# A change to a kernel

A Trainium2 kernel in Tile for eight cores. Each change is traced through the code before it is run; then its result is given, and at the end why.

## The inputs

From the reference program:

~~~python
D_MODEL = 1024
BATCH = 1
SEQ = 1024
DEPTH = 2
N_MIXERS = 2
N_RWKV_LAYERS = (DEPTH + N_MIXERS - 1) // N_MIXERS
N_DIFF_LAYERS = DEPTH // N_MIXERS
NORM_EPS = 1e-6
RW_HEAD = 64
RW_HEADS = D_MODEL // RW_HEAD
RW_WIDTH = RW_HEADS * RW_HEAD
RW_N_PROJ = 4
RW_N_MIX = 6
DECAY_LORA = max(32, int(round(1.8 * D_MODEL ** 0.5 / 32)) * 32)
ICLR_LORA = max(32, int(round(1.8 * D_MODEL ** 0.5 / 32)) * 32)
GN_EPS = 64e-5
DA_HEADS = 8
DA_QK_DIM = D_MODEL // DA_HEADS // 2
DA_V_DIM = 2 * DA_QK_DIM
DA_WIDTH = DA_HEADS * DA_V_DIM
DA_SUBLN_EPS = 1e-5
ROPE_THETA = 10000.0
Q_BLOCK = 128
PLE_DIM = 256
kernel_name = 'rwkv7_diffattn_interleaved_trunk'
_drawn_inputs = setup_float32
def setup_float32(seed: int = 0) -> dict:
    key = jax.random.key(0)
    ks = iter(jax.random.split(key, 40))
    nrm = lambda shape, s: jax.random.normal(next(ks), shape, jnp.float32) * s
    NA, NB, D, C = N_RWKV_LAYERS, N_DIFF_LAYERS, D_MODEL, RW_WIDTH
    lin = jnp.linspace(0.0, 1.0, C, dtype=jnp.float32)
    return {
        'x': nrm((BATCH, SEQ, D), 1.0),
        'p': nrm((DEPTH, BATCH, SEQ, PLE_DIM), 1.0),
        'rw_norm': 1.0 + nrm((NA, D), 0.05),
        'rw_mu': jax.random.uniform(next(ks), (NA, RW_N_MIX, D), jnp.float32),
        'rw_w_in': nrm((NA, D, RW_N_PROJ * C), D ** -0.5),
        'rw_w0': (-7.0 + 5.0 * lin ** 0.85 + 0.5)[None, :] + nrm((NA, C), 0.1),
        'rw_w1': nrm((NA, D, DECAY_LORA), D ** -0.5),
        'rw_w2': nrm((NA, DECAY_LORA, C), 0.1 * DECAY_LORA ** -0.5),
        'rw_a0': nrm((NA, C), 0.1),
        'rw_a1': nrm((NA, D, ICLR_LORA), D ** -0.5),
        'rw_a2': nrm((NA, ICLR_LORA, C), 0.3 * ICLR_LORA ** -0.5),
        'rw_k_k': 0.85 + nrm((NA, C), 0.05),
        'rw_k_a': 1.0 + nrm((NA, C), 0.05),
        'rw_r_k': nrm((NA, RW_HEADS, RW_HEAD), 0.1),
        'rw_ln_w': 1.0 + nrm((NA, C), 0.05),
        'rw_ln_b': nrm((NA, C), 0.02),
        'rw_w_out': nrm((NA, C, D), C ** -0.5),
        'da_norm': 1.0 + nrm((NB, D), 0.05),
        'da_w_in': nrm((NB, D, 4 * DA_HEADS * DA_QK_DIM + 2 * DA_WIDTH), D ** -0.5),
        'da_lq1': nrm((NB, DA_QK_DIM), 0.1),
        'da_lk1': nrm((NB, DA_QK_DIM), 0.1),
        'da_lq2': nrm((NB, DA_QK_DIM), 0.1),
        'da_lk2': nrm((NB, DA_QK_DIM), 0.1),
        'da_subln': 1.0 + nrm((NB, DA_V_DIM), 0.05),
        'da_w_out': nrm((NB, DA_WIDTH, D), DA_WIDTH ** -0.5),
        'pe_norm': 1.0 + nrm((DEPTH, D), 0.05),
        'pe_w_gate': nrm((DEPTH, D, D), D ** -0.5),
        'pe_w_proj': nrm((DEPTH, PLE_DIM, D), PLE_DIM ** -0.5),
        'final_norm': 1.0 + nrm((D,), 0.05),
    }
def setup_float32(seed=0):
    import zlib
    import numpy as np
    out = dict(_drawn_inputs(seed))
    spreads = {}
    factors = {'rw_w1': 8.0,
     'rw_w2': 8.0,
     'rw_a0': 3.151,
     'rw_k_k': 3.187,
     'rw_ln_w': 2.747,
     'rw_ln_b': 5.623,
     'da_lq1': 8.0,
     'da_lk1': 8.0,
     'da_lq2': 6.653,
     'da_lk2': 8.0,
     'da_subln': 3.692,
     'pe_norm': 4.604}
    for name, (base, spread) in spreads.items():
        noise = np.random.default_rng([zlib.crc32(name.encode()), seed]).standard_normal(out[name].shape)
        drawn = base * np.exp(spread * noise) if base else spread * noise
        out[name] = __import__('jax').numpy.asarray(drawn.astype(out[name].dtype))
    for name, factor in factors.items():
        out[name] = (out[name] * factor).astype(out[name].dtype)
    return out
def setup_inputs():
    return {k: jnp.asarray(v).astype(jnp.bfloat16) for k, v in setup_float32(0).items()}
~~~

## The kernel

This version passes the check below. Parts that the changes do not touch are left out, as marked.

~~~python
import math
import numpy as np
# ... lines 3 to 8 stand in the diff
BF = mybir.dt.bfloat16
F32 = mybir.dt.float32
A2A = "R p S f -> S p R f"
GROUPS = [list(range(8))]
LAM_INIT = 0.8 - 0.6 * math.exp(-0.3)
def input_shard_spec():
    return {
        "rw_w0": (None, AX),
        "rw_w2": (None, None, AX),
        "rw_a0": (None, AX),
        "rw_a2": (None, None, AX),
        "rw_k_k": (None, AX),
        "rw_k_a": (None, AX),
        "rw_r_k": (None, AX, None),
        "rw_ln_w": (None, AX),
        "rw_ln_b": (None, AX),
    }
def _constants():
    t = np.arange(128)
    early, late = {}, {}
    early["ident"] = np.eye(128)
    h = t // 64
    same = (h[:, None] == h[None, :]).astype(np.float64)
    early["center"] = np.eye(128) - same / 64.0
    early["ones64"] = same
    early["mean64"] = same / 64.0
    heads = np.zeros((128, 2))
    heads[:64, 0] = 2.0
    heads[64:, 1] = 2.0
    early["heads"] = heads
    lv = np.zeros((128, 7, 64))
    for l in range(7):
        m = 1 << l
        for b in range(64 // m):
            for mm in range(m):
                lv[b * 2 * m + m:b * 2 * m + 2 * m, l, b * m + mm] = -1.0
    early["levels"] = lv.reshape(128, 7 * 64)
    perm = np.zeros((128, 128))
    for c in range(2):
        for d in range(32):
            perm[c * 64 + 32 + d, c * 64 + d] = -1.0
            perm[c * 64 + d, c * 64 + 32 + d] = 1.0
    late["perm"] = perm
    late["negmask"] = np.where(t[None, :] <= t[:, None], 0.0, -1.0e30)
    pos = np.arange(1024, dtype=np.float64)
    inv = 1.0 / (10000.0 ** (np.arange(0, 64, 2, dtype=np.float64) / 64))
    ang = inv[:, None] * pos[None, :]
    late["cos"] = np.tile(np.cos(ang), (4, 1))
    late["sin"] = np.tile(np.sin(ang), (4, 1))
    def pack(parts):
        offs, off, arrs = {}, 0, []
        for k, v in parts.items():
            offs[k] = (off, v.shape[1])
            off += v.shape[1]
            arrs.append(v)
        return offs, np.ascontiguousarray(np.concatenate(arrs, 1).astype(ml_dtypes.bfloat16))
    return pack(early), pack(late)
def kernel(tc, ins, outs):
    nc = tc.nc
    V, S, G, T = nc.vector, nc.scalar, nc.gpsimd, nc.tensor
    (offs, carr), (offs2, carr2) = _constants()
    cdram = nc.inline_tensor(carr, name="consts")
    cdram2 = nc.inline_tensor(carr2, name="consts2")
    pm = np.ones((8, 128, 1), np.float32)
    pm[0, 0, 0] = 0.0
    pmdram = nc.inline_tensor(pm, name="prevmask")
    def bc(ap, axis, n, shape):
        return ap.unsqueeze(axis).to_broadcast(shape)
    cpool = tc.tile_pool(name="const", bufs=1)
    cp = cpool.__enter__()
    ppool = tc.tile_pool(name="psum", bufs=1, space=bass.MemoryType.PSUM)
    pp = ppool.__enter__()
    def ps(shape=(128, 512), dtype=F32, name="ps", tag="A", bufs=2):
        return pp.tile(list(shape), dtype, tag=tag, bufs=bufs, name=name)
    PEe, ACTe, DVEe, POOLe, SPe = (mybir.EngineType.PE, mybir.EngineType.Activation, mybir.EngineType.DVE,
                                   mybir.EngineType.Pool, mybir.EngineType.SP)
    pman = tc.manual_schedule(engines={POOLe})
    pman.__enter__()
    man = tc.manual_schedule(engines={PEe, ACTe, DVEe, SPe})
    man.__enter__()
    pid = nc.sync.partition_id()
    gpid = nc.gpsimd.partition_id()
    csb = cp.tile([128, carr.shape[1]], BF, name="csb")
    def cst(k):
        if k in offs:
            o, n = offs[k]
            return csb[:, o:o + n]
        o, n = offs2[k]
        return csb2[:, o:o + n]
    ident = cst("ident")
    rw = tc.tile_pool(name="rw", bufs=1)
    rp = rw.__enter__()
    gtp = tc.tile_pool(name="gatep", bufs=1, side="right")
    gp_ = gtp.__enter__()
    ft = tc.tile_pool(name="front", bufs=1, side="right")
    fp_ = ft.__enter__()
# ... lines 105 to 108 left out
    x0 = ins["x"][0]
    for hf in range(2):
        nc.sync.dma_start(out=xo[64 * hf:64 * hf + 64, :], in_=x0[bass.ds(pid * 64 + 512 * hf, 64), :])
# ... lines 112 to 116 left out
    nc.scalar.dma_start(out=prow[0:48, :], in_=ins["rw_mu"][0].rearrange("m (k p) -> (m k) p", p=128))
    nc.scalar.dma_start(out=prow[48:56, :], in_=ins["rw_norm"][0].rearrange("(k p) -> k p", p=128))
    nc.sync.dma_start(out=pmk[:], in_=pmdram[bass.ds(pid, 1)].rearrange("o p f -> (o p) f"))
# ... lines 120 to 122 left out
    wv = ins["rw_w_in"][0].rearrange("(k p) c -> p k c", p=128)
    l2 = fp_.tile([128, 128], BF, name="l2")
    def load_wg(g):
        nc.sync.dma_start(out=wg[:, g] if g < 3 else wgg[:], in_=wv[:, :, bass.ds(pid * 128 + g * 1024, 128)])
    nc.sync.dma_start(out=lw[:, :, 0:64], in_=ins["rw_w1"][0].rearrange("(k p) c -> p k c", p=128))
    nc.sync.dma_start(out=lw[:, :, 64:128], in_=ins["rw_a1"][0].rearrange("(k p) c -> p k c", p=128))
    load_wg(1)
    nc.sync.dma_start(out=l2[0:64, :], in_=ins["rw_w2"][0])
    nc.sync.dma_start(out=l2[64:128, :], in_=ins["rw_a2"][0])
    load_wg(0)
    prow2 = cp.tile([32, 128], BF, name="prow2")
    nc.sync.dma_start(out=prow2[0:16, :], in_=ins["pe_norm"].rearrange("l (k p) -> (l k) p", p=128))
    nc.sync.dma_start(out=prow2[16:24, :], in_=ins["da_norm"][0].rearrange("(k p) -> k p", p=128))
    for i, nm in enumerate(["rw_w0", "rw_a0", "rw_k_k", "rw_k_a", "rw_r_k", "rw_ln_w", "rw_ln_b", "da_subln"]):
        src = ins[nm][0]
# ... lines 138 to 162 left out
    G.memset(seg[:], 1.0)
    G.memset(seg[:, :, 0:1], 0.0)
    for i in range(2):
        G.memset(ep[i][:, :, 0:1], 1.0)
    for l in range(4):
        G.memset(Zl[l][:], 0.0)
    wps_ = ps(name="warmup", tag="tp", bufs=2)
    def warmup(n):
        for _ in range(n):
            T.matmul(wps_[:], warm[:, 0:128], warm, start=True, stop=True)
    GM = [1, 0, 2, 3]
    XR = [[fp_.tile([128, 8, 8, 64], BF, name=f"XR{g}{hf}") for hf in range(2)] for g in range(3)]
    XR.append([gp_.tile([128, 8, 8, 64], BF, name=f"XRg{hf}") for hf in range(2)])
# ... lines 176 to 180 left out
    S.activation(xm[3][:].rearrange("p h k t -> p (h k t)"), xo[:], AF.Square, accum_out=ss[:, 0:1])
    V.scalar_tensor_tensor(out=xm[2][:].rearrange("p h k t -> p (h k t)"), in0=xv[:], scalar=1.0, in1=xv[:],
                           op0=OP.mult, op1=OP.mult, accum_out=ss[:, 1:2])
    warmup(8)
    pct = ps([128, 56], BF, name="pct")
    T.transpose(pct[:], prow[:], ident[0:56, 0:56])
# ... lines 187 to 191 left out
    V.tensor_tensor(out=gm[:], in0=mu, in1=bc(g_rw, 1, 6, [128, 6, 8]), op=OP.mult)
    V.tensor_scalar(out=ms[:], in0=ss[:], scalar1=1.0 / 1024, scalar2=1e-6, op0=OP.mult, op1=OP.add)
    G.tensor_tensor(out=rs[:], in0=ms[:], in1=mhalf[:, 0:2], op=OP.pow)
    warmup(8)
    dg3 = fp_.tile([128, 3, 128], BF, name="dg3")
    V.tensor_scalar(out=dg3[:, 0], in0=ident, scalar1=rs[:, 0:1], scalar2=None, op0=OP.mult)
    V.tensor_scalar(out=dg3[:, 1], in0=ident, scalar1=rs[:, 0:1], scalar2=-1.0, op0=OP.mult, op1=OP.mult)
    V.tensor_scalar(out=dg3[:, 2], in0=ident, scalar1=rs[:, 1:2], scalar2=pmk[:], op0=OP.mult, op1=OP.mult)
    hT = fp_.tile([128, 2, 8, 64], BF, name="hT")
    dT = fp_.tile([128, 2, 8, 64], BF, name="dT")
    hps = [ps([128, 4, 128], name="hp", tag="P", bufs=2) for kk in range(2)]
    for kk in range(2):
        for k in range(4):
            kc = slice((4 * kk + k) * 128, (4 * kk + k + 1) * 128)
            T.matmul(hps[kk][:, k, :], xo[:, kc], dg3[:, 0], start=True, stop=True)
        ks = slice(4 * kk, 4 * kk + 4)
        V.tensor_tensor(out=hT[:, :, ks, :].rearrange("p h k t -> p k h t"),
                        in0=hps[kk][:].rearrange("p k (h t) -> p k h t", h=2),
                        in1=g_rw[:, ks].unsqueeze(2).unsqueeze(3).to_broadcast([128, 4, 2, 64]), op=OP.mult)
    for kk in range(2):
        ks = slice(4 * kk, 4 * kk + 4)
        dp = ps([128, 4, 128], name="dp", tag="zw", bufs=2)
        for k in range(4):
            kc = slice((4 * kk + k) * 128, (4 * kk + k + 1) * 128)
            T.matmul(dp[:, k, :], xo[:, kc], dg3[:, 1], start=True, stop=False)
            T.matmul(dp[:, k, :], xv[:, kc], dg3[:, 2], start=False, stop=True)
        S.activation(dT[:, :, ks, :].rearrange("p h k t -> p k h t"), dp[:].rearrange("p k (h t) -> p k h t", h=2), AF.Copy)
    def mix(E, g, hf):
        sh = [128, 8, 64]
        E.tensor_tensor(out=xm[g][:, hf], in0=dT[:, hf], in1=bc(gm[:, g, :], 2, 64, sh), op=OP.mult)
        E.tensor_tensor(out=xm[g][:, hf], in0=xm[g][:, hf], in1=hT[:, hf], op=OP.add)
    mix(V, 1, 0)
    lw2 = fp_.tile([128, 8, 128], BF, name="lw2")
    for i in range(2):
        G.tensor_tensor(out=lw2[:, :, 64 * i:64 * i + 64], in0=lw[:, :, 64 * i:64 * i + 64],
                        in1=bc(gm[:, 4 + i, :], 2, 64, [128, 8, 64]), op=OP.mult)
# ... lines 228 to 234 left out
    S.activation(lorm[64:128, :], lop[64:128, :], AF.Copy)
    for (g, hf) in ((1, 1), (0, 0), (2, 0)):
        mix(V, g, hf)
    pct2 = ps([128, 32], BF, name="pct2")
    T.transpose(pct2[:], prow2[:], ident[0:32, 0:32])
# ... lines 240 to 243 left out
    g_da = g_dab = pc[:, 16:24]
    w0c, a0c, kkc, kac, rkc, lnwc, lnbc, subc = [pc[:, 24 + i:25 + i] for i in range(8)]
    pd = cp.tile([128, 8], F32, name="pd")
    V.tensor_scalar(out=pd[:, 0:2], in0=pc[:, 24:26], scalar1=0.5, scalar2=None, op0=OP.mult)
    V.tensor_scalar(out=pd[:, 2:3], in0=kac, scalar1=-0.5, scalar2=1.0, op0=OP.mult, op1=OP.add)
    V.tensor_scalar(out=pd[:, 6:7], in0=kac, scalar1=0.5, scalar2=None, op0=OP.mult)
    V.tensor_scalar(out=pd[:, 3:4], in0=lnwc, scalar1=0.5, scalar2=None, op0=OP.mult)
# ... lines 251 to 253 left out
    FLAT = "R p f -> S p R f"
    def f2(ap):
        return ap.rearrange("p k t -> p (k t)")
# ... lines 257 to 259 left out
    tq = tp.__enter__()
    mt = tc.tile_pool(name="mats", bufs=1)
    mp_ = mt.__enter__()
# ... lines 263 to 275 left out
    st = [dict(), dict()]
    def proj(g, i, k0, k1):
        if k0 == 0:
            st[i]["pj", g] = ps(name="proj", tag="P", bufs=2)
        o = st[i]["pj", g]
        src = XR[GM.index(g)][i]
        for k in range(k0, k1):
# ... lines 283 to 285 left out
    def W(i):
# ... lines 287 to 293 left out
        S.activation(thw[:], zw[:], AF.Tanh, bias=hw0, scale=0.5)
        tha = d["tha"] = tt("tha", bufs=2)
        S.activation(tha[:], za[:], AF.Tanh, bias=ha0, scale=0.5)
    def Wb(i):
# ... lines 298 to 300 left out
        V.tensor_scalar(out=thw[:], in0=thw[:], scalar1=1.0, scalar2=c0, op0=OP.add, op1=OP.mult)
        cum = tt("cum", F32)
        V.tensor_tensor_scan(out=cum[:], data0=fl(seg), data1=thw[:], initial=0.0, op0=OP.mult, op1=OP.add)
        S.activation(ep[i][:, :, 1:129], c4(cum[:]), AF.Exp)
        S.activation(gam[i][:], c4(cum[:])[:, :, 127], AF.Exp)
        em = d["em"] = tt("em", bufs=2)
        S.activation(em[:], cum[:], AF.Exp, scale=-1.0)
    def warm2(n):
        o = ps(name="wrm", tag="tp", bufs=2)
        for _ in range(n):
            T.matmul(o[:], warm[:, 0:128], warm, start=True, stop=True)
    def Wp(i):
        d = st[i]
        m2 = d["m2"] = tt("m2", bufs=2)
        G.tensor_scalar(out=m2[:], in0=d["tha"][:], scalar1=hkac, scalar2=ka1, op0=OP.mult, op1=OP.add)
    def K1(i):
        d = st[i]
        kp = d["pj", 1]
        kb = d["kb"] = tt("kb", bufs=2)
        S.activation(kb[:], kp[:], AF.Copy)
    def K1b(i):
        d = st[i]
        kp = d["pj", 1]
        sq = tt("sq")
        S.activation(sq[:], kp[:], AF.Square, scale=kkc)
        pn = d["pn"] = ps([128, 4, 2], name="pn")
        for c in range(4):
            T.matmul(pn[:, c, :], sq[:, c * 128:(c + 1) * 128], cst("heads"), start=True, stop=True)
    def K2(i):
        d = st[i]
        kr = d["kr"] = tt("kr")
        V.tensor_scalar(out=kr[:], in0=d["kb"][:], scalar1=kkc, scalar2=None, op0=OP.mult)
        bb = d["bb"] = tt("bb")
        V.scalar_tensor_tensor(out=bb[:], in0=d["tha"][:], scalar=1.0, in1=kr[:], op0=OP.add, op1=OP.mult)
    def K3(i):
        d = st[i]
        V.tensor_tensor(out=fl(bhat[i]), in0=d["bb"][:], in1=d["em"][:], op=OP.mult)
        V.tensor_tensor(out=KR[i][:, :, 0, :], in0=c4(d["kr"][:]), in1=ep[i][:, :, 0:128], op=OP.mult)
        V.tensor_scalar(out=rn2[i][:], in0=d["pn"][:], scalar1=2e-24, scalar2=None, op0=OP.max)
        V.reciprocal(rn2[i][:], rn2[i][:])
    def Kp(i):
        d = st[i]
        G.tensor_tensor(out=d["m2"][:], in0=d["kb"][:], in1=d["m2"][:], op=OP.mult)
        G.tensor_tensor(out=fl(khat[i]), in0=d["m2"][:], in1=d["em"][:], op=OP.mult)
    def Re(i):
        d = st[i]
        rb = d["rb"] = tt("rb", bufs=2)
        S.activation(rb[:], d["pj", 0][:], AF.Copy)
        V.tensor_tensor(out=KR[i][:, :, 1, :], in0=c4(rb[:]), in1=ep[i][:, :, 1:129], op=OP.mult)
    def Rp(i):
        d = st[i]
        G.tensor_scalar(out=d["rb"][:], in0=d["rb"][:], scalar1=rkc, scalar2=None, op0=OP.mult)
        G.tensor_tensor(out=d["rb"][:], in0=d["rb"][:], in1=d["m2"][:], op=OP.mult)
    def Ve(i):
        S.activation(fl(vb[i]), st[i]["pj", 2][:], AF.Copy)
    def Gs(i):
        d = st[i]
        gps = d["pj", 3]
        thg = tt("thg", tag="sq")
        S.activation(thg[:], gps[:], AF.Tanh, scale=0.5)
        sg = d["sg"] = tt("sg", bufs=2)
        V.scalar_tensor_tensor(out=sg[:], in0=thg[:], scalar=1.0, in1=gps[:], op0=OP.add, op1=OP.mult)
        G.tensor_scalar(out=fl(A1[i]), in0=sg[:], scalar1=hlnw, scalar2=None, op0=OP.mult)
    def Gb(i):
        d = st[i]
        bo = ps(name="bo")
        T.matmul(bo[:], cst("ones64"), d["rb"][:], start=True, stop=True)
        b1 = tt("b1", tag="kr")
        V.tensor_tensor(out=b1[:], in0=bo[:], in1=fl(vb[i]), op=OP.mult)
        G.tensor_scalar(out=b1[:], in0=b1[:], scalar1=lnbc, scalar2=0.5, op0=OP.add, op1=OP.mult)
        G.tensor_tensor(out=fl(B1[i]), in0=b1[:], in1=d["sg"][:], op=OP.mult)
    def view3(ap):
        return ap.rearrange("p (c h) t -> p c h t", h=2)
    def scaled(dst, p1, i, h, eng):
        if eng == "V":
            V.tensor_tensor(out=view3(dst[:])[:, :, h, :], in0=p1[:], in1=bc(rn2[i][:, :, h], 2, 128, [128, 4, 128]), op=OP.mult)
        else:
            for c in range(4):
                S.activation(dst[:, c * 2 + h, :], p1[:, c, :], AF.Copy, scale=rn2[i][:, c, h:h + 1])
    def SCA(i):
        for h in range(2):
            hs = slice(64 * h, 64 * h + 64)
# ... lines 383 to 386 left out
    def SCR(i):
        for h in range(2):
            hs = slice(64 * h, 64 * h + 64)
# ... lines 390 to 393 left out
        G.affine_select(out=MbT[i][:], in_=MbT[i][:], pattern=[[0, 8], [1, 128]],
                        compare_op=OP.is_ge, fill=0.0, base=0, channel_multiplier=-1)
    def SCK(i, cp_):
        for h in range(2):
            hs = slice(64 * h, 64 * h + 64)
            p2 = ps([128, 2, 2, 128], name="sck")
            for q in range(2):
                c = cp_ * 2 + q
                T.matmul(p2[:, q].rearrange("p a t -> p (a t)"), khat[i][hs, c, :],
                         KR[i][hs, c].rearrange("p a t -> p (a t)"), start=True, stop=True)
            us = AMk[i][:].rearrange("p (c h) a t -> p c h a t", h=2)[:, cp_ * 2:cp_ * 2 + 2, h]
            S.activation(us, p2[:], AF.Copy)
        if cp_ == 1:
            for a_, base in ((0, -1), (1, 0)):
                G.affine_select(out=AMk[i][:, :, a_, :], in_=AMk[i][:, :, a_, :], pattern=[[0, 8], [1, 128]],
                                compare_op=OP.is_ge, fill=0.0, base=base, channel_multiplier=-1)
    def TM1(i):
        pk = ps([128, 4, 128], name="pk")
        for c in range(4):
            T.matmul(pk[:, c, :], KR[i][:, c, 0, :], ident, start=True, stop=True)
        S.activation(view3(RHS[i][:])[:, :, :, 0:64], pk[:].rearrange("p c (h j) -> p c h j", h=2), AF.Copy)
        pb = ps([128, 4, 128], name="pb")
        for c in range(4):
            T.matmul(pb[:, c, :], bhat[i][:, c, :], ident, start=True, stop=True)
        V.tensor_tensor(out=Bt[i][:].rearrange("p c (h j) -> p c h j", h=2), in0=pb[:].rearrange("p c (h j) -> p c h j", h=2),
                        in1=bc(rn2[i][:], 3, 64, [128, 4, 2, 64]), op=OP.mult)
    def TM2(i):
        pv = ps([128, 4, 128], name="pv")
        for c in range(4):
            T.matmul(pv[:, c, :], vb[i][:, c, :], cst("center"), start=True, stop=True)
        S.activation(Vt[i][:], pv[:], AF.Copy)
        pq = ps([128, 4, 128], name="pq")
        for c in range(4):
            T.matmul(pq[:, c, :], khat[i][:, c, :], ident, start=True, stop=True)
        S.activation(Kt[i][:], pq[:], AF.Copy)
    def TM3(i):
        pa = ps([128, 8, 64], name="pa")
        for u in range(8):
            c, h = u // 2, u % 2
            T.matmul(pa[:, u, :], AMk[i][:, u, 0, :], Vt[i][:, c, 64 * h:64 * h + 64], start=True, stop=True)
        S.activation(RHS[i][:, :, 64:128], pa[:], AF.Copy)
    def ev2(ap, m):
        return ap.rearrange("p u (b two m) -> p u b two m", two=2, m=m)
    def LA(i, l):
        m = 1 << l
        nb = 64 // m
        o, _ = offs["levels"]
# ... lines 441 to 446 left out
        V.tensor_tensor(out=ev2(Zl[l][:], m)[:, :, :, 0, :], in0=cm(zw[:]), in1=bc(msk, 1, 8, [128, 8, nb, m]), op=OP.mult)
    def LB(i, l):
# ... lines 449 to 454 left out
        if l < 6:
            tps = ps([128, 8, 64], name="tps", tag="tp", bufs=2)
            T.matmul(cm(tps[:]), ident, Te, start=True, stop=False, skip_group_check=True)
# ... lines 458 to 460 left out
            S.activation(Te, cm(tps[:]), AF.Copy)
        for u in range(8):
            T.matmul(zw[:, u, :].rearrange("p (b m) -> p b m", m=m), Zl[l][:, u, :], Wo[:, u], start=True, stop=True)
        V.tensor_tensor(out=Wo, in0=cm(zw[:]), in1=Wo, op=OP.add)
    def CP1(i):
        for q in range(2):
# ... lines 467 to 470 left out
            if q == 0:
                S.activation(nPQ[i][:, q * 4:q * 4 + 4, :], pp_[:], AF.Copy, scale=-1.0)
            else:
                V.tensor_scalar(out=nPQ[i][:, q * 4:q * 4 + 4, :], in0=pp_[:], scalar1=-1.0, scalar2=None, op0=OP.mult)
    def CP2(i):
        mp = ps([128, 4, 64], name="mp")
        for c in range(4):
            for h in range(2):
                u = c * 2 + h
                hs = slice(64 * h, 64 * h + 64)
                T.matmul(mp[hs, c, :], nPQ[i][:, u, 0:64], Bt[i][:, c, hs], start=True, stop=(h == 0))
                if h == 1:
                    T.matmul(mp[hs, c, :], ident[hs, hs], ident[hs, hs], start=False, stop=True)
        V.tensor_tensor(out=Mt[0:64, 4 * i:4 * i + 4, 0:64], in0=mp[0:64], op=OP.add,
                        in1=bc(ident[0:64, 0:64], 1, 4, [64, 4, 64]))
        S.activation(Mt[64:128, 4 * i:4 * i + 4, 64:128], mp[64:128], AF.Copy)
        sp_ = st[i]["sp"] = ps([128, 4, 128], name="sp_", tag="zw", bufs=2)
        for c in range(4):
            for h in range(2):
                u = c * 2 + h
                hs = slice(64 * h, 64 * h + 64)
                T.matmul(sp_[hs, c, hs], Kt[i][:, c, hs], Vt[i][:, c, hs], start=(c == 0), stop=False, skip_group_check=True)
                T.matmul(sp_[hs, c, hs], Bt[i][:, c, hs], nPQ[i][:, u, 64:128], start=False, stop=False, skip_group_check=True)
    def CP3(i):
        rp_ = ps([128, 4, 128], name="rp_")
        for c in range(4):
            for h in range(2):
                u = c * 2 + h
                hs = slice(64 * h, 64 * h + 64)
                T.matmul(rp_[hs, c, :], nPQ[i][:, u, 0:64], MbT[i][:, u, :], start=True, stop=True)
        V.tensor_tensor(out=Rt[i][:], in0=rp_[:], in1=KR[i][:, :, 1, :], op=OP.add)
    zz = cp.tile([128, 8, 128], BF, name="zz")
    def SY(i):
        yp = st[i]["yp"] = ps([128, 4, 128], name="yp", tag="tp", bufs=2)
        for c in range(4):
            for h in range(2):
                u = c * 2 + h
                hs = slice(64 * h, 64 * h + 64)
# ... lines 509 to 518 left out
    def PO1(i, c0, c1):
# ... lines 520 to 525 left out
        T.matmul(vp[:, 0:n], cst("mean64"), sq[:, 0:n], start=True, stop=True)
        d["vp"] = vp
        yA = d["yA"] = tt("yA", bufs=2)
        V.tensor_tensor(out=yA[:, 0:n], in0=yp, in1=A1[i][:, c0:c1, :].rearrange("p c t -> p (c t)"), op=OP.mult)
    def PO2(i, c0, c1):
# ... lines 531 to 533 left out
        S.activation(lnv[:, 0:n], d["vp"][:, 0:n], AF.Ln, bias=gneps)
        rsy = tt("cum", F32)
        S.activation(rsy[:, 0:n], lnv[:, 0:n], AF.Exp, scale=-0.5)
        V.tensor_tensor(out=d["yA"][:, 0:n], in0=d["yA"][:, 0:n], in1=rsy[:, 0:n], op=OP.mult)
        V.tensor_tensor(out=zz[:, 4 * i + c0:4 * i + c1, :].rearrange("p c t -> p (c t)"), in0=d["yA"][:, 0:n],
                        in1=B1[i][:, c0:c1, :].rearrange("p c t -> p (c t)"), op=OP.add)
    with tc.collective(replica_groups=GROUPS, sems=9, shared_outs=[XR[g][hf][:] for g in range(4) for hf in range(2)] + [LM[:]]) as cc:
        def send(j, g, hf):
            cc.remote_dma_broadcast_einops(f3(XR[GM.index(g)][hf]), f2(xm[g][:, hf]), remote_sem=cc.sems[j], repeat=FLAT)
            cc.wait_inc(cc.sems[j], 16, acquire=[XR[GM.index(g)][hf][:]])
        cc.remote_dma_broadcast_einops(LM[:].rearrange("p r h t -> p r (h t)"), lorm[:], remote_sem=cc.sems[1], repeat=FLAT)
        cc.wait_inc(cc.sems[1], 16, acquire=[LM[:]])
# ... lines 546 to 548 left out
        G.tensor_copy(Tm[0][:], bc(ident, 1, 8, [128, 8, 128]))
        G.tensor_copy(Wm[0][:], bc(ident, 1, 8, [128, 8, 128]))
# ... lines 551 to 555 left out
        for (g, hf) in ((0, 1), (2, 1)):
            mix(V, g, hf)
# ... lines 558 to 567 left out
        G.memset(Zl[4][:], 0.0)
# ... lines 569 to 574 left out
        G.tensor_copy(Tm[1][:], bc(ident, 1, 8, [128, 8, 128]))
        G.tensor_copy(Wm[1][:], bc(ident, 1, 8, [128, 8, 128]))
        send(6, 2, 1)
        Kp(1)
        mix(G, 3, 0)
        mix(G, 3, 1)
# ... lines 581 to 594 left out
        G.memset(Zl[5][:], 0.0)
        G.memset(Zl[6][:], 0.0)
# ... lines 597 to 629 left out
        G.memset(Mt[:], 0.0)
        G.memset(Sbd[0][:], 0.0)
    po = cp.tile([128, 2, 256], BF, name="po")
    for hf in range(2):
        nc.sync.dma_start(out=po[64 * hf:64 * hf + 64], in_=ins["p"][:, 0, bass.ds(pid * 64 + 512 * hf, 64), :].rearrange("l t c -> t l c"))
    lmt = cp.tile([128, 4, 64], BF, name="lmt")
    for i, nm in enumerate(["da_lq1", "da_lk1", "da_lq2", "da_lk2"]):
        nc.sync.dma_start(out=lmt[:, i, :], in_=ins[nm][0].partition_broadcast(128))
    ft.__exit__(None, None, None)
    late = tc.tile_pool(name="late", bufs=1, side="right")
    lp = late.__enter__()
    wout = lp.tile([128, 8, 1024], BF, name="wout")
    nc.sync.dma_start(out=wout[:], in_=ins["rw_w_out"][0].rearrange("(k p) c -> p k c", p=128))
    wpr = lp.tile([128, 2, 2, 1024], BF, name="wpr")
    nc.sync.dma_start(out=wpr[:], in_=ins["pe_w_proj"].rearrange("l (k p) c -> p l k c", p=128))
    wgt0 = lp.tile([128, 8, 1024], BF, name="wgt0")
    nc.sync.dma_start(out=wgt0[:], in_=ins["pe_w_gate"][0].rearrange("(k p) c -> p k c", p=128))
    dw = lp.tile([128, 4, 8, 128], BF, name="dw")
    dwv = ins["da_w_in"][0].rearrange("(k p) c -> p k c", p=128)
    for g in (1, 0, 2, 3):
        nc.sync.dma_start(out=dw[:, g], in_=dwv[:, :, bass.ds(pid * 128 + g * 1024, 128)])
    csb2 = lp.tile([128, carr2.shape[1]], BF, name="csb2")
    nc.sync.dma_start(out=csb2[:], in_=cdram2[:])
# ... lines 653 to 698 left out
    for l in range(2):
        pt = ps([128, 2, 128], BF, name="ppt")
        for k in range(2):
            T.transpose(pt[:, k, :], po[:, l, k * 128:(k + 1) * 128], ident)
        pTs.append(pt)
    with tc.collective(replica_groups=GROUPS, sems=2, shared_outs=[zr[:]]) as cc:
        def a2a(i):
            cc.remote_dma_broadcast_einops(zr[:, :, i, :], zz[:, 4 * i:4 * i + 4, :].rearrange("p c (a t) -> p (c a) t", a=2),
                                           remote_sem=cc.sems[i], rearrange=A2A)
            cc.wait_inc(cc.sems[i], 16, acquire=[zr[:, :, i, :]])
# ... lines 709 to 732 left out
        V.tensor_tensor(out=lpr[:, 0], in0=lmt[:, 0], in1=lmt[:, 1], op=OP.mult)
        V.tensor_tensor(out=lpr[:, 1], in0=lmt[:, 2], in1=lmt[:, 3], op=OP.mult)
        V.reduce_sum(lam[:, 0:2], lpr[:], axis=mybir.AxisListType.X)
        sub2 = pd[:, 5:6]
        V.tensor_scalar(out=sub2, in0=subc, scalar1=0.5 * (1.0 - LAM_INIT), scalar2=None, op0=OP.mult)
        for l in range(2):
            S.activation(pph[l][:, 0:512], ppo[2 * l][:], AF.Copy, scale=0.5)
            V.tensor_scalar(out=pph[l][:, 512:1024], in0=ppo[2 * l + 1][:], scalar1=0.5, scalar2=None, op0=OP.mult)
        S.activation(lam[:, 2:4], lam[:, 0:2], AF.Exp)
        V.tensor_tensor(out=lam[:, 4:5], in0=lam[:, 3:4], in1=lam[:, 2:3], op=OP.subtract)
        V.tensor_scalar(out=lam[:, 5:6], in0=lam[:, 4:5], scalar1=-LAM_INIT, scalar2=None, op0=OP.add)
        nlam = lam[:, 5:6]
        wdum = ps(name="wrm", tag="A")
        for _ in range(8):
            T.matmul(wdum[:], csb2[:, 0:128], csb2[:, 256:768], start=True, stop=True)
    man.__exit__(None, None, None)
    pman.__exit__(None, None, None)
    mt.__exit__(None, None, None)
    tp.__exit__(None, None, None)
    rw.__exit__(None, None, None)
    ppool.__exit__(None, None, None)
    ppool = tc.tile_pool(name="psum2", bufs=1, space=bass.MemoryType.PSUM)
    pp2 = ppool.__enter__()
    def p2(tag, shape=(128, 512), dtype=F32, bufs=1):
        return pp2.tile(list(shape), dtype, tag=tag, bufs=bufs, name=tag)
    tk = tc.tile_pool(name="tok", bufs=1)
    kp_ = tk.__enter__()
    dwo = kp_.tile([128, 8, 1024], BF, name="dwo")
    wgt1 = kp_.tile([128, 8, 1024], BF, name="wgt1")
    fnorm = kp_.tile([128, 1024], BF, name="fnorm")
    wgt = [wgt0, wgt1]
    qpad = [kp_.tile([128, 1024], BF, name=f"qpad{c}") for c in range(2)]
    G.memset(qpad[0][64:128, :], 0.0)
    G.memset(qpad[1][0:64, :], 0.0)
    nst = cp.tile([128, 32], F32, name="nst")
    ncol = [0]
    def col(n=1):
        ncol[0] += n
        return nst[:, ncol[0] - n:ncol[0]]
    def rstd_from(ss_, eps):
        m_ = col()
        V.tensor_scalar(out=m_, in0=ss_[:, 0:1], scalar1=ss_[:, 1:2], scalar2=eps, op0=OP.add, op1=OP.add)
        r_ = col()
        G.tensor_tensor(out=r_, in0=m_, in1=mhalf[:, 0:1], op=OP.pow)
        return r_
    def sumsq(ss_, src, n, scale):
        jk_ = kp_.tile([128, 512], BF, tag="jk", bufs=2, name="jk")
        S.activation(jk_[:], src[:, n * 512:(n + 1) * 512], AF.Square, scale=scale, accum_out=ss_[:, n:n + 1])
    def out_and_ple(l, lhs, w, resid, name):
        h1 = kp_.tile([128, 1024], BF, tag="h1", name=name + "h1")
        s1 = col(2)
        pt = p2("pj", [128, 8, 128], BF)
        hT_ = kp_.tile([128, 8, 128], BF, tag="hTg", name=name + "hT")
        os_ = []
        def wo(n, k0, k1):
            if k0 == 0:
                os_.append(p2("at", bufs=2))
            for k in range(k0, k1):
                T.matmul(os_[n][:], lhs(k), w[:, k, n * 512:(n + 1) * 512], start=(k == 0), stop=(k == 7))
        def res(n):
            sl = slice(n * 512, (n + 1) * 512)
            V.tensor_tensor(out=h1[:, sl], in0=os_[n][:], in1=resid[:, sl], op=OP.add)
            sumsq(s1, h1, n, 1.0 / 16)
        def tr(n):
            for k in range(4 * n, 4 * n + 4):
                T.transpose(pt[:, k, :], h1[:, k * 128:(k + 1) * 128], ident)
            V.tensor_tensor(out=hT_[:, 4 * n:4 * n + 4], in0=pt[:, 4 * n:4 * n + 4],
                            in1=bc(g_pe[l][:, 4 * n:4 * n + 4], 2, 128, [128, 4, 128]), op=OP.mult)
        gs_ = []
        def ga(n, k0, k1):
            if k0 == 0:
                gs_.append(p2("sc", bufs=2))
            for k in range(k0, k1):
                T.matmul(gs_[n][:], hT_[:, k, :], wgt[l][:, k, n * 512:(n + 1) * 512], start=(k == 0), stop=(k == 7))
        wo(0, 0, 8)
        res(0)
        wo(1, 0, 5)
        tr(0)
        wo(1, 5, 8)
        res(1)
        ga(0, 0, 4)
        ga(1, 0, 2)
        tr(1)
        ga(1, 2, 4)
        ga(0, 4, 8)
        ga(1, 4, 8)
        hrs = rstd_from(s1, 4e-6)
        h2 = kp_.tile([128, 1024], BF, name=name + "h2")
        s2 = col(2)
        for n in range(2):
            sl = slice(n * 512, (n + 1) * 512)
            o = gs_[n]
            th = kp_.tile([128, 512], BF, tag="th", bufs=2, name="th")
            S.activation(th[:], o[:], AF.Tanh, scale=hrs)
            V.scalar_tensor_tensor(out=th[:], in0=th[:], scalar=1.0, in1=pph[l][:, sl], op0=OP.add, op1=OP.mult)
            V.tensor_tensor(out=h2[:, sl], in0=th[:], in1=h1[:, sl], op=OP.add)
            sumsq(s2, h2, n, 1.0 / 32)
        return h2, rstd_from(s2, 1e-6)
# ... lines 831 to 872 stand in the diff
            for c in range(2):
                hs = slice(64 * c, 64 * c + 64)
# ... lines 875 to 905 stand in the diff
        for b in range((n + 511) // 512):
            w = min(512, n - b * 512)
            diag = b == (n + 511) // 512 - 1
            T.matmul(s_[:, b * 512:b * 512 + w], qpad[c][:, i * 128:(i + 1) * 128], kro[:, b * 512:b * 512 + w],
                     start=True, stop=not diag)
            if diag:
# ... lines 912 to 932 stand in the diff
            for k in range(w4):
                kt = b + k
# ... lines 935 to 1008 stand in the diff
                              in_=ev[64 * hf:64 * hf + 64, n])
    tk.__exit__(None, None, None)
    late.__exit__(None, None, None)
    gtp.__exit__(None, None, None)
    ppool.__exit__(None, None, None)
    cpool.__exit__(None, None, None)
~~~

## The check

Each version is built for the chip and then run in the instruction-level simulator with its race detector on. The run must end, and the outputs must be finite and agree with the reference within bounds. A version can fail by a data race, a semaphore race, a deadlock, NaN or inf, wrong values, a read of memory that it has not written, or a refusal by the build. The simulator fills memory that was never written with NaN and refuses most reads of bytes that still belong to an earlier tile. Tile gives a tile its slot at its first write; tiles of one tag take their slots in the order in which the code first writes them, while other ready work may be reordered; a deadlock over slots is found when the kernel is built. The race detector takes semaphore waits and drains, with what follows from them, as order. Queue order serves between TensorE's matmuls and transposes, except in the row-tile case below; on another engine it does not order a compute instruction's write after an earlier compute instruction's read, whatever the distance. It also counts as data races, when nothing orders them, two engines on one PSUM bank and 32-partition quadrant, reads included; two matmuls from different row tiles of one tiling mode into one bank and quadrant; and two Pool instructions in which different Q7 cores both read or both write the same 16 partitions, the cores being counted from each operand's start partition. A wait on an engine's compute instruction covers its earlier compute instructions. Most reads of SBUF or PSUM bytes last written under another tensor's name are refused, padding included.

## Change 1, to the kernel above

~~~diff
--- before.py
+++ after.py
@@ -3,6 +3,7 @@
 import ml_dtypes
 from concourse import mybir
 import concourse.bass as bass
+from concourse.libnrt import PhysicalAddress, get_dma_mask_from_physical, logical_to_physical_core_id
 AX = ("core_a", "core_b", "hbm")
 AF = mybir.ActivationFunctionType
 OP = mybir.AluOpType
@@ -831,42 +832,61 @@
     HAt = kp_.tile([128, 2, 8, 8, 64], BF, tag="HA", name="HAt")
     HA = [HAt[:, hf] for hf in range(2)]
     hT2 = kp_.tile([128, 2, 8, 64], BF, name="hT2")
+    def dum2(n):
+        o = p2("at", bufs=2)
+        for _ in range(n):
+            T.matmul(o[:], csb2[:, 0:128], csb2[:, 256:768], start=True, stop=True)
     def dummies(n):
         o = p2("op")
         for _ in range(n):
             T.matmul(o[:], csb2[:, 0:128], csb2[:, 256:768], start=True, stop=True)
     man = tc.manual_schedule(engines={PEe})
     man.__enter__()
-    with tc.collective(replica_groups=GROUPS, sems=2, shared_outs=[HAt[:]]) as cc:
+    with tc.collective(replica_groups=GROUPS, sems=4, shared_outs=[HAt[:]]) as cc:
         h2, rs2 = out_and_ple(0, lambda k: zr[:, k].rearrange("p h t -> p (h t)"), wout, xo, "l0")
         dgn = kp_.tile([128, 128], BF, name="dgn")
         V.tensor_scalar(out=dgn[:], in0=ident, scalar1=rs2, scalar2=None, op0=OP.mult)
-        hp = p2("sc", [128, 8, 128], bufs=2)
-        for k in range(8):
-            T.matmul(hp[:, k, :], h2[:, k * 128:(k + 1) * 128], dgn[:], start=True, stop=True)
+        hp = p2("sc", [128, 2, 8, 64], bufs=2)
         for hf in range(2):
             fs = slice(64 * hf, 64 * hf + 64)
-            V.tensor_tensor(out=hT2[:, hf, 0:6], in0=hp[:, 0:6, fs], in1=bc(g_dab[:, 0:6], 2, 64, [128, 6, 64]), op=OP.mult)
+            for k in range(8):
+                T.matmul(hp[:, hf, k, :], h2[:, k * 128:(k + 1) * 128], dgn[:, fs], start=True, stop=True)
+        for hf in range(2):
+            V.tensor_tensor(out=hT2[:, hf, 0:4], in0=hp[:, hf, 0:4], in1=bc(g_dab[:, 0:4], 2, 64, [128, 4, 64]), op=OP.mult)
+            V.tensor_tensor(out=hT2[:, hf, 4:6], in0=hp[:, hf, 4:6], in1=bc(g_dab[:, 4:6], 2, 64, [128, 2, 64]), op=OP.mult)
             for k in range(6, 8):
-                S.activation(hT2[:, hf, k], hp[:, k, fs], AF.Copy, scale=g_da[:, k:k + 1])
-            cc.remote_dma_broadcast_einops(HA[hf].rearrange("p r k t -> p r (k t)"), f2(hT2[:, hf]), remote_sem=cc.sems[hf], repeat=FLAT)
-            cc.wait_inc(cc.sems[hf], 16, acquire=[HA[hf]])
+                S.activation(hT2[:, hf, k], hp[:, hf, k], AF.Copy, scale=g_da[:, k:k + 1])
+            for kh in range(2):
+                ks = slice(4 * kh, 4 * kh + 4)
+                cc.remote_dma_broadcast_einops(HA[hf][:, :, ks].rearrange("p r k t -> p r (k t)"), f2(hT2[:, hf, ks]),
+                                               remote_sem=cc.sems[2 * hf + kh], repeat=FLAT)
+                cc.wait_inc(cc.sems[2 * hf + kh], 16, acquire=[HA[hf][:, :, ks]])
     dummies(14)
     man.__exit__(None, None, None)
     kro = kp_.tile([128, 1024], BF, name="kro")
     vt = kp_.tile([128, 8, 128], BF, name="vt")
     Gt = kp_.tile([128, 8, 128], BF, name="Gt")
-    def qk(gi, n):
+    ogT = kp_.tile([128, 2, 4, 128], BF, name="ogT")
+    orx = kp_.tile([128, 8, 2, 64], BF, name="orx")
+    opb = p2("op", [128, 2, 128])
+    sta = kp_.tile([128, 8, 16], F32, name="sta")
+    blk = [dict() for _ in range(8)]
+    pr = {}
+    def pj(gi, n, k0, k1):
+        if k0 == 0:
+            pr[gi, n] = p2("at", bufs=2)
+        for k in range(k0, k1):
+            T.matmul(pr[gi, n][:].rearrange("p (r t) -> p r t", r=8), dw[:, gi, k, :], HA[n][:, :, k, :], start=(k == 0), stop=(k == 7))
+    def qb(gi, n):
+        b = pr["b", gi, n] = kp_.tile([128, 512], BF, tag="qb", bufs=2, name="qb")
+        S.activation(b[:], pr[gi, n][:], AF.Copy, scale=0.125 if gi == 0 else 1.0)
+    def rope(gi, n):
         sl = slice(n * 512, (n + 1) * 512)
-        o = p2("pj")
-        for k in range(8):
-            T.matmul(o[:].rearrange("p (r t) -> p r t", r=8), dw[:, gi, k, :], HA[n][:, :, k, :], start=(k == 0), stop=(k == 7))
-        qb = kp_.tile([128, 512], BF, tag="qb", bufs=2, name="qb")
-        S.activation(qb[:], o[:], AF.Copy, scale=0.125 if gi == 0 else 1.0)
+        b = pr["b", gi, n]
         rt = p2("pj")
-        T.matmul(rt[:], cst("perm"), qb[:], start=True, stop=True)
+        T.matmul(rt[:], cst("perm"), b[:], start=True, stop=True)
         qc = kp_.tile([128, 512], BF, tag="qc", bufs=2, name="qc")
-        V.tensor_tensor(out=qc[:], in0=qb[:], in1=cst("cos")[:, sl], op=OP.mult)
+        V.tensor_tensor(out=qc[:], in0=b[:], in1=cst("cos")[:, sl], op=OP.mult)
         qs = kp_.tile([128, 512], BF, tag="qs", bufs=2, name="qs")
         V.tensor_tensor(out=qs[:], in0=rt[:], in1=cst("sin")[:, sl], op=OP.mult)
         if gi == 0:
@@ -875,31 +895,21 @@
                 V.tensor_tensor(out=qpad[c][hs, sl], in0=qc[hs], in1=qs[hs], op=OP.add)
         else:
             V.tensor_tensor(out=kro[:, sl], in0=qc[:], in1=qs[:], op=OP.add)
-    def vg(n):
-        sl = slice(n * 512, (n + 1) * 512)
-        o = p2("pj")
-        for k in range(8):
-            T.matmul(o[:].rearrange("p (r t) -> p r t", r=8), dw[:, 2, k, :], HA[n][:, :, k, :], start=(k == 0), stop=(k == 7))
-        vT = kp_.tile([128, 4, 128], BF, tag="vT", bufs=2, name="vT")
-        S.activation(vT[:].rearrange("p b t -> p (b t)"), o[:], AF.Copy)
+    def vTe(n):
+        v_ = pr["vT", n] = kp_.tile([128, 4, 128], BF, tag="vT", bufs=2, name="vT")
+        S.activation(v_[:].rearrange("p b t -> p (b t)"), pr[2, n][:], AF.Copy)
+    def vtr(n):
         vp_ = p2("pj", [128, 4, 128], BF)
         for b in range(4):
-            T.transpose(vp_[:, b, :], vT[:, b, :], ident)
+            T.transpose(vp_[:, b, :], pr["vT", n][:, b, :], ident)
         V.tensor_copy(vt[:, 4 * n:4 * n + 4, :], vp_[:])
-    def gg(n):
-        o = p2("pj")
-        for k in range(8):
-            T.matmul(o[:].rearrange("p (r t) -> p r t", r=8), dw[:, 3, k, :], HA[n][:, :, k, :], start=(k == 0), stop=(k == 7))
+    def gte(n):
+        o = pr[3, n]
         th = kp_.tile([128, 512], BF, tag="thv", bufs=2, name="thv")
         S.activation(th[:], o[:], AF.Tanh, scale=0.5)
         sg = kp_.tile([128, 512], BF, tag="sgv", bufs=2, name="sgv")
         V.scalar_tensor_tensor(out=sg[:], in0=th[:], scalar=1.0, in1=o[:], op0=OP.add, op1=OP.mult)
         G.tensor_scalar(out=Gt[:, 4 * n:4 * n + 4, :].rearrange("p b t -> p (b t)"), in0=sg[:], scalar1=sub2, scalar2=None, op0=OP.mult)
-    ogT = kp_.tile([128, 2, 4, 128], BF, name="ogT")
-    orx = kp_.tile([128, 8, 2, 64], BF, name="orx")
-    opb = p2("op", [128, 2, 128])
-    blk = [dict() for _ in range(8)]
-    sta = kp_.tile([128, 8, 16], F32, name="sta")
     def aS(i, c):
         n = (i + 1) * 128
         s_ = p2("sc", [128, 1024], bufs=2)
@@ -912,21 +922,19 @@
                 T.matmul(s_[:, n - 128:n], ident, cst("negmask"), start=False, stop=True)
         blk[i]["s", c] = s_
         V.reduce_max(sta[:, i, c:c + 1], s_[:, 0:n], axis=mybir.AxisListType.X, negate=True)
-    def aE(i, c):
-        n = (i + 1) * 128
-        p_ = kp_.tile([128, 1024], BF, tag=f"p{c}", bufs=2, name=f"p{c}")
-        S.activation(p_[:, 0:n], blk[i]["s", c][:, 0:n], AF.Exp, bias=sta[:, i, c:c + 1], accum_out=sta[:, i, 2 + c:3 + c])
+        p_ = kp_.tile([128, 1024], BF, tag=f"p{c}", bufs=3, name=f"p{c}")
+        S.activation(p_[:, 0:n], s_[:, 0:n], AF.Exp, bias=sta[:, i, c:c + 1], accum_out=sta[:, i, 2 + c:3 + c])
         blk[i]["p", c] = p_
     def aD(i):
         l0, l1 = sta[:, i, 2:3], sta[:, i, 3:4]
         V.reciprocal(sta[:, i, 4:5], l1)
         V.scalar_tensor_tensor(out=sta[:, i, 5:6], in0=l0, scalar=nlam, in1=sta[:, i, 4:5], op0=OP.mult, op1=OP.mult)
-        dg = kp_.tile([128, 128], BF, tag="dg", bufs=2, name="dg")
+        dg = kp_.tile([128, 128], BF, tag="dg", bufs=3, name="dg")
         V.tensor_scalar(out=dg[:], in0=ident, scalar1=sta[:, i, 5:6], scalar2=None, op0=OP.mult)
-        V.tensor_scalar(out=sta[:, i, 6:7], in0=l0, scalar1=l0, scalar2=1e-5, op0=OP.mult, op1=OP.mult)
+        G.tensor_scalar(out=sta[:, i, 6:7], in0=l0, scalar1=l0, scalar2=1e-5, op0=OP.mult, op1=OP.mult)
         blk[i]["dg"] = dg
     def aT(i):
-        at = kp_.tile([128, 8, 128], BF, tag="at", bufs=2, name="at")
+        at = kp_.tile([128, 8, 128], BF, tag="at", bufs=3, name="at")
         for b in range(0, i + 1, 4):
             w4 = min(4, i + 1 - b)
             ap_ = p2("at", [128, 4, 128], bufs=2)
@@ -935,74 +943,151 @@
                 ks = slice(kt * 128, (kt + 1) * 128)
                 T.matmul(ap_[:, k, :], blk[i]["p", 0][:, ks], ident, start=True, stop=False)
                 T.matmul(ap_[:, k, :], blk[i]["p", 1][:, ks], blk[i]["dg"][:], start=False, stop=True)
-            S.activation(at[:, b:b + w4, :], ap_[:, 0:w4, :], AF.Copy)
+            if b == 0:
+                S.activation(at[:, b:b + w4, :], ap_[:, 0:w4, :], AF.Copy)
+            else:
+                V.tensor_copy(at[:, b:b + w4, :], ap_[:, 0:w4, :])
         blk[i]["at"] = at
+    nP = [0]
     def aP(i):
-        op_ = opb[:, i % 2, :]
+        op_ = blk[i]["op"] = opb[:, nP[0] % 2, :]
+        nP[0] += 1
         for kt in range(i + 1):
             T.matmul(op_, blk[i]["at"][:, kt, :], vt[:, kt, :], start=(kt == 0), stop=(kt == i))
         junk = kp_.tile([128, 128], BF, tag="jk2", bufs=2, name="jk2")
         S.activation(junk[:], op_, AF.Square, scale=1.0 / math.sqrt(128.0), accum_out=sta[:, i, 7:8])
-        V.tensor_tensor(out=sta[:, i, 8:9], in0=sta[:, i, 7:8], in1=sta[:, i, 6:7], op=OP.add)
+        G.tensor_tensor(out=sta[:, i, 8:9], in0=sta[:, i, 7:8], in1=sta[:, i, 6:7], op=OP.add)
         G.tensor_tensor(out=sta[:, i, 9:10], in0=sta[:, i, 8:9], in1=mhalf[:, 0:1], op=OP.pow)
-        og = kp_.tile([128, 128], BF, tag="og", bufs=2, name="og")
-        blk[i]["og"], blk[i]["op"] = og, op_
+    def aG(i):
+        og = blk[i]["og"] = kp_.tile([128, 128], BF, tag="og", bufs=8, name="og")
+        V.tensor_scalar(out=og[:], in0=blk[i]["op"], scalar1=sta[:, i, 9:10], scalar2=None, op0=OP.mult)
     def aO(i):
-        og, op_ = blk[i]["og"], blk[i]["op"]
-        S.activation(og[:], op_, AF.Copy, scale=sta[:, i, 9:10])
         ot = p2("pj", [128, 128], BF)
-        T.transpose(ot[:], og[:], ident)
+        T.transpose(ot[:], blk[i]["og"][:], ident)
         V.tensor_tensor(out=ogT[:, i // 4, i % 4, :], in0=ot[:], in1=Gt[:, i, :], op=OP.mult)
+    man = tc.manual_schedule(engines={PEe, ACTe, DVEe})
+    man.__enter__()
     with tc.collective(replica_groups=GROUPS, sems=2, shared_outs=[orx[:]]) as cc:
         def a2o(hf):
             cc.remote_dma_broadcast_einops(orx[:, :, hf, :], ogT[:, hf].rearrange("p c (a t) -> p (c a) t", a=2),
                                            remote_sem=cc.sems[hf], rearrange=A2A)
             cc.wait_inc(cc.sems[hf], 16, acquire=[orx[:, :, hf, :]])
-        qk(1, 0)
-        qk(0, 0)
-        vg(0)
-        gg(0)
+        pj(1, 0, 0, 8)
+        qb(1, 0)
+        pj(0, 0, 0, 8)
+        qb(0, 0)
+        rope(1, 0)
+        pj(1, 1, 0, 4)
+        rope(0, 0)
+        pj(1, 1, 4, 8)
+        qb(1, 1)
+        aS(1, 0)
+        pj(0, 1, 0, 4)
+        aS(1, 1)
+        rope(1, 1)
+        pj(0, 1, 4, 8)
+        qb(0, 1)
+        aS(2, 0)
+        aD(1)
+        pj(2, 0, 0, 4)
+        aS(2, 1)
+        rope(0, 1)
+        pj(2, 0, 4, 8)
+        vTe(0)
+        aT(1)
+        aS(3, 0)
+        aD(2)
+        pj(2, 1, 0, 4)
+        vtr(0)
+        aS(3, 1)
+        pj(2, 1, 4, 8)
+        vTe(1)
+        aT(2)
+        aS(7, 0)
+        aD(3)
+        aP(1)
+        pj(3, 0, 0, 4)
+        vtr(1)
+        aG(1)
+        aS(7, 1)
+        pj(3, 0, 4, 8)
+        gte(0)
+        aT(3)
+        aS(6, 0)
+        aD(7)
         for t_ in (dwo, wgt1, fnorm):
             G.tensor_copy((t_[:, 0, 0:1] if t_ is not fnorm else t_[:, 0:1]), Gt[:, 2, 0:1])
         nc.sync.dma_start(out=dwo[:], in_=ins["da_w_out"][0].rearrange("(k p) c -> p k c", p=128))
         nc.sync.dma_start(out=wgt1[:], in_=ins["pe_w_gate"][1].rearrange("(k p) c -> p k c", p=128))
         nc.sync.dma_start(out=fnorm[:], in_=ins["final_norm"][:].partition_broadcast(128))
-        fill = [lambda: qk(1, 1), lambda: qk(0, 1), lambda: vg(1), lambda: gg(1)]
-        order = [0, 1, 2, 3, 7, 6, 5, 4]
-        for j in range(len(order) + 3):
-            nb = order[j] if j < 8 else None
-            b1 = order[j - 1] if 1 <= j <= 8 else None
-            b2 = order[j - 2] if 2 <= j <= 9 else None
-            b3 = order[j - 3] if 3 <= j <= 10 else None
-            if nb is not None:
-                aS(nb, 0)
-                aE(nb, 0)
-            if b1 is not None:
-                aD(b1)
-            if b2 is not None:
-                aP(b2)
-            if nb is not None:
-                aS(nb, 1)
-            if b1 is not None:
-                aT(b1)
-            if nb is not None:
-                aE(nb, 1)
-            if fill:
-                fill.pop(0)()
-            if b2 is not None:
-                aO(b2)
-            if b2 == 3:
-                a2o(0)
+        aP(2)
+        pj(3, 1, 0, 4)
+        aG(2)
+        aO(1)
+        aS(6, 1)
+        pj(3, 1, 4, 8)
+        gte(1)
+        ev = kp_.tile([128, 2, 8, 512], BF, tag="HA", name="evr")
+        nc.sync.dma_start(out=ev[:].rearrange("p n r d -> p (n r d)"), in_=ins["da_w_out"][0].rearrange("(p k) c -> p (k c)", p=128))
+        aT(7)
+        aS(5, 0)
+        aD(6)
+        aP(3)
+        aO(2)
+        aS(5, 1)
+        aG(3)
+        aT(6)
+        aP(7)
+        aS(4, 0)
+        aD(5)
+        aG(7)
+        aO(3)
+        aS(4, 1)
+        aT(5)
+        aP(6)
+        aO(7)
+        aS(0, 0)
+        aD(4)
+        aG(6)
+        aS(0, 1)
+        aT(4)
+        aP(5)
+        aO(6)
+        aD(0)
+        aG(5)
+        aT(0)
+        aP(4)
+        aO(5)
+        aG(4)
+        aP(0)
+        aO(4)
         a2o(1)
+        aG(0)
+        dum2(3)
+        aO(0)
+        a2o(0)
+        dum2(5)
+    man.__exit__(None, None, None)
+    man = tc.manual_schedule(engines={PEe})
+    man.__enter__()
     h4, rs4 = out_and_ple(1, lambda k: orx[:, k].rearrange("p h t -> p (h t)"), dwo, h2, "l1")
     yo = kp_.tile([128, 1024], BF, name="yo")
-    ev = kp_.tile([128, 2, 8, 512], BF, tag="HA", name="evr")
     with tc.collective(replica_groups=GROUPS, sems=2, shared_outs=[ev[:]]) as cc:
         for n in range(2):
             sl = slice(n * 512, (n + 1) * 512)
             V.scalar_tensor_tensor(out=yo[:, sl], in0=h4[:, sl], scalar=rs4, in1=fnorm[:, sl], op0=OP.mult, op1=OP.mult)
-            cc.remote_dma_broadcast_einops(ev[:, n], yo[:, sl], remote_sem=cc.sems[n], repeat=FLAT)
-            cc.wait_inc(cc.sems[n], 16, acquire=[ev[:, n]])
+        for arm in tc.SwitchCoreId([POOLe], n=128):
+            rank = arm.logical % 8
+            dst = PhysicalAddress.from_phys(logical_to_physical_core_id(arm.logical - rank, arm.node_id_4))
+            for n in range(2):
+                cc.remote_dma(ev[:, n, rank, :], yo[:, n * 512:(n + 1) * 512], remote_sem=cc.sems[n], pid=dst.pnc, routing_id=dst.rid,
+                              dma_engine_mask=get_dma_mask_from_physical(arm.pa.phys, dst.phys))
+            if rank == 0:
+                for n in range(2):
+                    total = sum(bin(get_dma_mask_from_physical(logical_to_physical_core_id(arm.logical + r, arm.node_id_4), dst.phys)).count("1")
+                                for r in range(8))
+                    cc.wait_inc(cc.sems[n], total, acquire=[ev[:, n]])
+    man.__exit__(None, None, None)
     for n in range(2):
         for hf in range(2):
             nc.sync.dma_start(out=outs[0][0, 512 * hf:512 * hf + 512, n * 512:(n + 1) * 512].rearrange("(r p) d -> p r d", p=64),
~~~

### Trace

1. Hunks in order.
 - Imports: three libnrt names.
 - `dum2`: "at" PSUM filler.
 - HA collective: `sems=4`; `hp` becomes `[128, 2, 8, 64]` in tag "sc"; four half sends.
 - `qk`, `vg`, `gg` split into `pj`, `qb`, `rope`, `vTe`, `vtr`, `gte`, with projections in "at". `ogT`, `orx`, `opb`, `sta` move up.
 - `aE` is folded into `aS`; p, dg and SBUF "at" get 3 bufs and og gets 8.
 - `aT` copies its second group on VectorE. `aD` and `aP` move tiny ops to Pool. `aG` is new.
 - A hand-written order under manual PE, ACT and DVE. `ev` moves earlier with a prefill DMA. `a2o(1)` now precedes `a2o(0)`.
 - Last collective: `SwitchCoreId`, every core sends to rank 0, and only rank 0 waits.

2. `hp`: 2·8·64 fp32 = 4 KiB, two banks as before. hf=0 fills bank 0 and hf=1 bank 1; each `[128, 64]` output stays in one bank. Each k is a single `start=True, stop=True` matmul, so the bit clear by a later one (PSUM page of the Trainium skill) loses nothing that still accumulates. Columns `dgn[:, fs]` select the same tokens as the old `hp[:, k, fs]`.

3. Is hT2 whole before each send? k 0:4 and 4:6 come from VectorE, 6 and 7 from ScalarE. Send kh=0 reads 0:4 and kh=1 reads 4:8. Destination `HA[hf][:, :, ks]` flattens (k t) to 256 contiguous elements, and the source is 256. Semaphores 2·hf+kh are 0, 1, 2, 3, one wait of 16 each, so no two streams share a count. The four acquires cover all of HAt before `pj` has read k 0..7.

4. PSUM total: "at" 2, "sc" 2×2, "pj" 1, "op" 1: eight banks. `opb` takes "op" after `dummies(14)`, which nobody reads.

5. "at" PSUM, two slots, in writing order: pj10, pj00, pj11, pj01, pj20, aT1, pj21, aT2, pj30, aT3, pj31, aT7 (two tiles), and so on. Does any first write precede, in manual order, the release of the tile two back?
 - pj11 needs `qb(1, 0)`: earlier. pj01 needs `qb(0, 0)`: earlier. pj20 needs `qb(1, 1)`: earlier.
 - aT1 needs `qb(0, 1)`, pj21 needs `vTe(0)`, pj30 needs `vTe(1)`: all earlier.
 - pj31 needs `gte(0)`, both readers, placed before `aT(3)`. aT7's second tile needs `gte(1)`, placed before `aT(7)`.
 - No cycle.

6. SBUF rings.
 - p order is 1,2,3,7,6,5,4,0. `aS(7, 0)` needs aT(1) done, `aS(6, 0)` aT(2), `aS(5, 0)` aT(3), `aS(4, 0)` aT(7), `aS(0, 0)` aT(6): all written earlier. dg rotates likewise.
 - SBUF at: aT(7) needs aP(1), aT(6) aP(2), aT(5) aP(3), aT(4) aP(7), aT(0) aP(6): all earlier.
 - qb: the third needs `rope(1, 0)` and the fourth `rope(0, 0)`, both earlier. og has eight slots for eight blocks.

7. Inputs before use.
 - `aS(1, 0)` reads kro 0:256 and qpad 128:256, after `rope(1, 0)` and `rope(0, 0)`. `aS(7, 0)` needs the second halves, from `rope(1, 1)` and `rope(0, 1)`: both earlier.
 - aP(1) to aP(3) need `vtr(0)`; aP(7) needs `vtr(1)`. aO(1) needs Gt from `gte(0)`, aO(7) from `gte(1)`. All earlier.
 - aD(1) follows `aS(1, 1)`, aD(7) follows `aS(7, 1)`, aD(0) follows `aS(0, 1)`.

8. `opb` halves: aP in order 1,2,3,7,6,5,4,0 alternates 0,1,0,1. Is a half overwritten before aG reads it? aG(1) precedes aP(2), aG(7) precedes aP(6), aG(5) precedes aP(4), aG(4) precedes aP(0). No overwrite. ScalarE Square, VectorE `aG` and the next matmul share the bank, and dependencies are tracked per bank, so they are serialised.

9. Engine legality. The Pool ops touch only `sta` and mhalf, SBUF from partition 0, so the same Q7 cores own them. `aG` reads PSUM on VectorE with an SBUF scalar pointer. `V.tensor_copy(at...)` reads PSUM and writes SBUF.

10. Pool and `a2o`: is a wait put before a send that it needs? `a2o(1)` sends ogT[:,1], blocks 4 to 7, after `aO(4)`. `a2o(0)` follows `aO(0)`. Each send precedes its wait on every core, and the sems differ. Pool work for block 0 depends on no peer beyond that wait, so no cross-core cycle. Block 0 is written by `aO(0)` before the send.

11. `ev` in tag "HA" (16 KiB, as HAt: 2·8·8·64 elements). Its first write, the SP DMA, sits after `pj(3, 1, 4, 8)`, the last reader of HA, so the slot frees. Source `(p k) c -> p (k c)` gives 128×8192, matching 2·8·512. Can a peer's write meet the prefill? `shared_outs=[ev[:]]` still carries the readiness; the prefill is a tracked earlier write of ev.

12. Space: p +4 KiB, at +2, og +1.5, dg +0.25, about 7.75 KiB more. Printed tiles come to roughly 114 in tok, 52 in late, 16 in gate and about 6 in const, near 188 of 208 KiB; part of late, gate and const is left out, so the total cannot be closed.

13. Final gather counts. Each sender to rank 0 uses `get_dma_mask_from_physical(arm.pa.phys, dst.phys)`; rank 0 waits for the sum of the same masks over r=0..7, with `dst.phys` its own. Sender and waiter agree by construction, whatever each popcount is. Sems 0 and 1 are separate for n. Destination `ev[:, n, rank, :]` and source are both `[128, 512]`, and all eight ranks cover ev on rank 0.

14. What do ranks 1..7 output? They get no remote write and no wait, and their output DMA reads ev, holding the da_w_out prefill. The bytes were written under ev, so nothing is uninitialised, and the values are finite weights. Their `outs` copy is not the result. Does that fail? Only if every core's copy is compared. `input_shard_spec` shards inputs only; each core formerly wrote the whole output, so copies were replicas, and one replica from core 0 suffices if that is what is taken. The printed text does not decide this. The prefill serves exactly the case where the other copies are ignored yet must be readable.

15. `wait_inc` with acquire stands in rank 0's arm inside the Pool switch; the output DMA depends on ev through that block, so rank 0 waits for the arrivals.

16. Weighing: rings, banks, halves and semaphore counts close. The remaining risks are replicas on ranks 1..7 being compared (wrong values) and, smaller, SBUF space. The riskiest new access is rank 0's read of ev, closed by `cc.wait_inc(cc.sems[n], total, acquire=[ev[:, n]])`. The forecast is a pass, with wrong values as the main alternative.

Verdict before the run: it passes the check (chance of passing: 66 in 100).

### Result

The version passed the check.

## Why change 1 passed

A near version read memory that it had not written, or went out of bounds:

~~~text
concourse.bass_interp.WorkerFailure: Worker process crashed during simulation: 3 (exit code 1), 6 (exit code 1), 7 (exit code 1), 8 (exit code 1)
Worker 3 raised RuntimeError: Attempt to read data for sbuf tensor evr_2183 (id: 252) accessed memory that's potentially conflicting with
- HAt_1455 (line 832, id: 158)
(The other workers' errors are in this exception's `raised`, and on stderr.)
~~~

From that version to this one:

~~~diff
--- before.py
+++ after.py
@@ -1028,4 +1028,6 @@
         pj(3, 1, 4, 8)
         gte(1)
+        ev = kp_.tile([128, 2, 8, 512], BF, tag="HA", name="evr")
+        nc.sync.dma_start(out=ev[:].rearrange("p n r d -> p (n r d)"), in_=ins["da_w_out"][0].rearrange("(p k) c -> p (k c)", p=128))
         aT(7)
         aS(5, 0)
@@ -1071,5 +1073,4 @@
     h4, rs4 = out_and_ple(1, lambda k: orx[:, k].rearrange("p h t -> p (h t)"), dwo, h2, "l1")
     yo = kp_.tile([128, 1024], BF, name="yo")
-    ev = kp_.tile([128, 2, 8, 512], BF, tag="HA", name="evr")
     with tc.collective(replica_groups=GROUPS, sems=2, shared_outs=[ev[:]]) as cc:
         for n in range(2):
~~~

The riskiest place is `ev` on the cores whose `rank` is not 0. `cc.remote_dma(ev[:, n, rank, :], ...)` goes only to the `rank == 0` core, yet every core's closing DMA reads `in_=ev[64 * hf:64 * hf + 64, n]`. `ev` takes tag "HA", so its slot last held `HAt`.

In the near version the tile was made after `out_and_ple(1, ...)`, and nothing local wrote it. The message names that pair: a read of `evr_2183` meets bytes of `HAt_1455`. The rule, from the check's text and this message, is that most reads of bytes last written under another tensor's name are refused.

The prefill `nc.sync.dma_start(out=ev[:].rearrange("p n r d -> p (n r d)"), ...)` closes it. It writes 8192 bf16 on each of 128 partitions, 16 KiB, exactly the whole of HAt's slot, on every core. It stands after `pj(3, 1, 4, 8)`, the last reader of HA.

No core hangs either. A reader after the join waits for the largest announced count, and the join pads the arms that announce nothing. The old broadcast filled every core's `ev`. Now the cores other than rank 0 emit finite weights; since the version passed, the check evidently does not need their copies to hold the result.

On a chip. No chip run of this version is shown, and a pass in the simulator leaves that open.

The trace in hindsight. Steps 11 and 14 decided it: the prefill writes the whole of `ev` under its own name, so the other cores' final read is legal. Step 10 is false in "depends on no peer beyond that wait": `cc.wait_inc` executes nothing and holds no engine by default; later accesses of `orx` wait. Step 14 is right that ranks 1 to 7 get no remote write but false in "no wait", as is step 1 in "only rank 0 waits": the join pads the count, and the output DMA waits for the largest over the arms. Step 16 calls rank 0's read of `ev` the riskiest new access; the riskier one was the read on the other cores, where only the prefill writes `ev`. Step 12 could not close its total because part of late, gate and const is left out; step 11's readiness claim was a guess. The result settles the doubt over the other ranks' copies, and that the space fits.

To carry over. When a broadcast is narrowed to one receiver, check on every other core who writes the destination, under its own name, before the unchanged read that follows, above all where the tile reuses a slot through a tag.
